# A change to a kernel

A Trainium2 kernel in raw Bass. Each change is traced through the code before it is run; then its result is given, and at the end why.

## The inputs

From the reference program:

~~~python
D_MODEL = 1024
BATCH = 1
SEQ = 256
DEPTH = 2
GRID_W = 64
CTX_LEN = 256
N_MIXERS = 3
D_FF = 2816
N_MOD = 9
EPS = 1e-6
SSD_D_INNER = 2 * D_MODEL
SSD_HEAD_DIM = 64
SSD_N_HEADS = SSD_D_INNER // SSD_HEAD_DIM
SSD_N_GROUPS = 4
SSD_D_STATE = 128
SSD_CONV_W = 5
SSD_CHUNK = 128
SSD_GN = SSD_N_GROUPS * SSD_D_STATE
SSD_CONV_DIM = SSD_D_INNER + 2 * SSD_GN
SSD_IN_DIM = SSD_D_INNER + SSD_CONV_DIM + 2 * SSD_N_HEADS
POOL_WINDOWS = (2, 4, 8, 16)
POOL_GROUPS = 4
POOL_GROUP_DIM = D_MODEL // POOL_GROUPS
HY_ORDER = 2
HY_SHORT_W = 3
HY_EMB_DIM = 33
HY_BANDS = (HY_EMB_DIM - 1) // 2
HY_FILTER_HIDDEN = 64
HY_MAX_DECAY = math.log(1e-2) / 0.3
HY_MIN_DECAY = math.log(1e-2) / 1.5
D_MIX = D_MODEL
HEAD_DIM = 64
N_Q_HEADS = 8
N_KV_HEADS = 2
GQA_GROUP = N_Q_HEADS // N_KV_HEADS
D_ATTN = N_Q_HEADS * HEAD_DIM
D_KV = N_KV_HEADS * HEAD_DIM
WINDOW = 128
ATT_BLOCK = 128
N_BUCKETS = 32
MAX_DISTANCE = 128
D_CONV = D_MIX // 4
CONV_WIDTH = 3
D_SGU = D_MIX // 4
SGU_GROUPS = 4
def setup_inputs(seed=0):
    out = dict(first_inputs(seed))
    for name, value in second_inputs(seed + 1).items():
        if name != "x":
            out[name + "_2"] = value
    return out
def setup_inputs(seed=0):
    import zlib
    import numpy as np
    out = dict(_drawn_inputs(seed))
    spreads = {}
    factors = {'ctx': 3.204,
     'ssd_conv_b': 5.695,
     'ssd_d': 4.73,
     'ssd_norm_g': 3.448,
     'pool_b': 6.861,
     'norm1_g_2': 5.423,
     'norm2_g_2': 8.0,
     'q_norm_g_2': 8.0,
     'k_norm_g_2': 8.0,
     'attn_sink_2': 7.869,
     'sgu_b_2': 8.0,
     'out_norm_g_2': 6.158}
    for name, (base, spread) in spreads.items():
        noise = np.random.default_rng([zlib.crc32(name.encode()), seed]).standard_normal(out[name].shape)
        drawn = base * np.exp(spread * noise) if base else spread * noise
        out[name] = __import__('jax').numpy.asarray(drawn.astype(out[name].dtype))
    for name, factor in factors.items():
        out[name] = (out[name] * factor).astype(out[name].dtype)
    return out
~~~

## The kernel

This version passes the check below. Parts that the changes do not touch are left out, as marked.

~~~python
from contextlib import ExitStack
import concourse.bass as bass
from concourse import mybir
F32 = mybir.dt.float32
U32 = mybir.dt.uint32
ACT = mybir.ActivationFunctionType
ALU = mybir.AluOpType
AX_X = mybir.AxisListType.X
P = 128
D = 1024
KB = D // P
T = 256
TT = T // P
# ... lines 14 to 16 left out
RING = 6
TILE = 2048
H, HD, G, N = 32, 64, 4, 128
D_INNER = H * HD
XB = D_INNER // P
CONV_W = 5
Q = 128
NCH = T // Q
# ... lines 25 to 27 left out
PH, TOPK, KEYS = 8, 16, 128
PICKS = PH * TOPK
# ... lines 30 to 37 left out
def consumed(stage, i):
    return BASE[stage] + i + 1
ADA = [("ada_w", 0, 3, 6, 0, 2), ("ada_w", 1, 0, 6, 0, 0), ("ada_w", 1, 6, 3, 0, 0), ("w_ada2", 0, 0, 6, 2, 0), ("w_ada2", 1, 0, 6, 2, 0)]
# ... lines 41 to 57 left out
def program(nc, A, stop=None):
    ctx = ExitStack()
    with ctx:
# ... lines 61 to 65 left out
        hT = sb("hT", [P, KB, T])
        u = sb("u", [P, KB, T])
        sq = sb("sq", [P, KB, T])
# ... lines 69 to 73 left out
        ones = sb("ones", [P, P])
# ... lines 75 to 82 left out
        mod0c = sb("mod0c", [P, 72])
# ... lines 84 to 93 left out
        arena = sb("arena", [P, AREA])
        psum = ctx.enter_context(nc.psum_tensor("psum", [P, 8, 512], F32))
        def at(off, *dims):
            n = 1
            for d in dims:
                n *= d
            assert off + n <= AREA, (off, dims)
            v = arena[:, off:off + n]
            if len(dims) == 1:
                return v
            names = "abcde"[:len(dims)]
            return v.rearrange(f"p ({' '.join(names)}) -> p {' '.join(names)}",
                               **{k: d for k, d in zip(names, dims)})
        def col(name, i, n=1):
            return cols[:, COLS[name][0] + i:COLS[name][0] + i + n]
# ... lines 109 to 111 left out
        asum = at(14336, 8, D)
        asum2 = at(22528, 3, D)
# ... lines 114 to 116 left out
        xtok = at(10240, NCH, D_INNER)
        btok = at(14336, NCH, G * N)
        xw = at(15360, 2, D_INNER)
        h_first = at(19456, 2, D_INNER)
# ... lines 121 to 129 stand in the diff
        diff = at(27544, NCH, 64)
        eal = at(27672, NCH, 64)
        wdt = at(27800, NCH, 64)
        dtw = at(25112, 3, T)[0:64]
        exp_a = sb("exp_a", [64, 1])
        cbm = at(25112, NCH, 2, 512)
        grstd = xw[:, 0, 0:1024].rearrange("p (a b) -> p a b", a=4)
# ... lines 137 to 148 left out
        AO = 3072
# ... lines 150 to 153 left out
        vtok = at(AO + 7936, TT, P)
        prob = at(AO + 8192, HEADS, T)
        probT = at(AO + 10240, HEADS, 2, P)
        small = at(AO + 12288, 8, HEADS)
        zpad = at(AO + 12352, 2, T + 2)
        cacc = at(AO + 12868, 2, T)
        vc = at(AO + 13380, 2, T)
        vrs = at(AO + 13892, 2, T)
        vntok = at(AO + 14404, TT, T)
        ors = at(AO + 14916, 3, T)
        gq8 = at(AO + 15684, 1)
# ... lines 165 to 174 stand in the diff
        PO = AO + 20480
        topv = at(PO, 16, TOPK)
        topf = at(PO + 256, 16, TOPK)
        dtop = at(PO + 512, 16, TOPK)
        bestv = at(PO + 768, PH, TOPK)
# ... lines 180 to 184 left out
        gate = at(PO + 1536, TT, PICKS)
        dots = at(PO + 1792, TT, PICKS)
        wexp = at(PO + 2048, TT, PICKS)
        dots16 = at(PO + 2304, TOPK)
        w16 = at(PO + 2320, TOPK)
        gsum = at(PO + 2336, 2, PH)
        gsub = at(PO + 2352, PH, TOPK)
        topi = sb("topi", [P, 16, TOPK], U32)
# ... lines 193 to 202 left out
        weights_consumed = sem("weights_consumed")
# ... lines 204 to 215 left out
        mods_ready = sem("mods_ready")
# ... lines 217 to 222 left out
        u_ready = sem("u_ready")
# ... lines 224 to 239 left out
        xw_ready = sem("xw_ready")
        state_done = sem("state_done")
        state_added = sem("state_added")
        cb_done = sem("cb_done")
        cbm_ready = sem("cbm_ready")
        xdt_ready = sem("xdt_ready")
        bc_done = sem("bc_done")
        seg_ready = sem("seg_ready")
        expseg_ready = sem("expseg_ready")
        expbc_ready = sem("expbc_ready")
        m_ready = sem("m_ready")
        eoff_ready = sem("eoff_ready")
        y_done = sem("y_done")
# ... lines 253 to 305 left out
        eidx_ready = sem("eidx_ready")
# ... lines 307 to 310 left out
        dots_saved = sem("dots_saved")
        dots_ready = sem("dots_ready")
# ... lines 313 to 318 left out
        NORMS = [
            (xT, col("norm_g", 0, 8), modcol(mod0, 0), modcol(mod0, 1), (x_in, 16), 1),
            (hT, col("norm_g", 0, 8), modcol(mod0c, 0), modcol(mod0c, 1), (h_in_sem, 16), 1),
# ... lines 322 to 335 left out
        FFN_GATE = [modcol(mod0, 2), modcol(mod0c, 2), modcol(mod0, 8), modcol(mod1, 2), modcol(mod1, 8)]
        FFN_DST = [xT, hT, xT, xT, xT]
        def u_done(n):
            return 8 * (n if n <= FINAL else n - 1)
        def place(h):
            return (h % 2) * (HEADS // 2) + h // 2
        def bank(b, off=0, n=512):
            return psum[:, b, off:off + n]
        def h_state(d, second):
            if not second:
                return h_first[:, d, :]
# ... lines 347 to 352 stand in the diff
            loaded = [0]
            def load(src, a, b):
                n = loaded[0]
                loaded[0] += 1
                if n >= RING:
                    sp.wait_ge(weights_consumed, n - RING + 1)
# ... lines 359 to 366 left out
            def load_ffn(n, l, f):
# ... lines 368 to 376 left out
                name, layer, group, count, _, _ = ADA[n]
                ada = rows_of(A[name][layer])
                if n == 2:
                    sp.wait_ge(weights_consumed, consumed("ssd_out", 7))
# ... lines 381 to 383 left out
                first = loaded[0]
                with sp.Fori(0, (FFN_ITERS - 3) // 2, 1) as it:
                    for j in range(6):
                        slot = (first + j) % RING
                        sp.wait_ge(weights_consumed, it * 6 + (first + j - RING + 1))
# ... lines 389 to 394 left out
                        sp.dma_start(dst, src).then_inc(weights_in[slot], 16)
                        if j < count:
                            sp.wait_ge(ada_step, it * ADA_STEPS[n] + (ADA_BASE[n] - ADA_STEPS[n] + ada_last(n, j)))
# ... lines 398 to 428 left out
        def _(pe):
            taken = [0]
# ... lines 431 to 435 left out
            def mm(out, lhsT, rhs, start, stop, shared=False):
                return nc.tensor.matmul(out, lhsT, rhs, start=start, stop=stop, skip_group_check=shared)
            def transpose(out, in_):
                return nc.tensor.transpose(out, in_, ident[0:in_.shape[0], 0:in_.shape[0]])
            def ada_rows(groups):
                for g in groups:
                    for i in range(4):
                        w = tile().rearrange("p (k n) -> p k n", k=2)
                        for k in range(2):
                            for half in range(2):
                                ins = mm(psum[0:2, 2 * g + half, :], silu_c[:, 2 * i + k, 0:2], w[:, k, half * 512:(half + 1) * 512],
                                         i == 0 and k == 0, i == 3 and k == 1)
                        ins.then_inc(weights_consumed, 1)
# ... lines 449 to 453 left out
            def ada_sums(n):
                count = ADA[n][3] + ADA[n][5]
# ... lines 456 to 467 stand in the diff
            def ffn(n):
                base = n * FFN_ITERS
                src = u
                def half(w, out):
                    w = w.rearrange("p (k n) -> p k n", k=KB)
                    for b in range(2):
                        for k in range(KB):
                            ins = mm(out[:, b * T:(b + 1) * T], w[:, k, b * P:(b + 1) * P], src[:, k, :], k == 0, k == KB - 1)
                    ins.then_inc(weights_consumed, 1)
                def down(w, s, first, last):
                    w = w.rearrange("p (f n) -> p f n", f=2)
                    for f in range(2):
                        for d in range(KB):
                            ins = mm(bank(d // 2, (d % 2) * T, T), w[:, f, d * P:(d + 1) * P],
                                     hid[:, s, f * T:(f + 1) * T], first and f == 0 and d % 2 == 0, last and f == 1, True)
                    ins.then_inc(weights_consumed, 1)
                def slot(i):
                    return wring[:, i % RING, :]
# ... lines 486 to 492 stand in the diff
                down(tile(), 0, True, False)
# ... lines 494 to 497 left out
                w0 = taken[0]
                with pe.Fori(0, (FFN_ITERS - 3) // 2, 1) as it:
                    for j in range(2):
                        for k in range(3):
                            i = w0 + 3 * j + k
                            if k == 2:
                                pe.wait_ge(hid_ready, it * 2 + (base + 3 + j))
                            pe.wait_ge(weights_in[i % RING], it * 16 + 16 * (i // RING + 1))
# ... lines 506 to 512 left out
            def project(stage, i, count, evicted, before, src, kb, width):
# ... lines 514 to 516 left out
                for b in range((width + P - 1) // P):
                    m = min(P, width - b * P)
                    for k in range(kb):
                        ins = mm(psum[0:m, i % 4, b * T:(b + 1) * T], w[:, k, b * P:b * P + m], src[:, k, :],
                                 k == 0, k == kb - 1)
                ins.then_inc(weights_consumed, 1)
# ... lines 523 to 525 left out
            ada_rows((0, 1))
            norm_sums(0)
# ... lines 528 to 537 stand in the diff
                n = 21 if lat else 11
                for i in range(n):
# ... lines 540 to 563 left out
            def ssd_states(k, c):
                pe.wait_ge(xw_ready, k + 1)
                if k == 0:
                    pe.wait_ge(proj_evicted, 11)
                elif k == 4:
# ... lines 569 to 572 left out
                    pe.wait_ge(tok_evicted, 10 if k == 0 else 20)
                for g in range(G):
# ... lines 575 to 581 stand in the diff
                ssd_states(k, first_chunk(d) if i == 0 else 1 - first_chunk(d))
            norm_sums(3)
# ... lines 584 to 588 left out
            for c in range(NCH):
                for g in range(G):
                    ins = mm(bank(4 + c, g * P, P), xbc[:, 16 + g, c * P:c * P + P], xbc[:, 20 + g, c * P:c * P + P],
                             True, True)
            ins.then_inc(cb_done, 1)
# ... lines 594 to 607 stand in the diff
                c, jb, d = BATCHES[b]
                pe.wait_ge(m_ready, b + 1)
                pe.wait_ge(eoff_ready, b + 1)
                pe.wait_ge(xdt_ready, 2 * c + d + 1)
                t = c * 8 + jb
                if d == 0 and t >= 2:
                    pe.wait_ge(y_evicted, t - 1)
                state = h_state(d, c != first_chunk(d))
# ... lines 616 to 628 stand in the diff
            for g in range(G):
                for k in range(4):
                    ins = mm(bank(g // 2, (g % 2) * T, T), ones[:], z[:, 4 * g + k, :], k == 0, k == 3)
# ... lines 632 to 636 left out
            norm_sums(4)
            ffn(2)
# ... lines 639 to 647 stand in the diff
            for g in range(4):
                for b in range(2):
                    for k in range(2):
                        ins = mm(bank(g, b * T, T), w[:, g, k, b * P:(b + 1) * P], pooled[:, 2 * g + k, :], k == 0, k == 1)
            ins.then_inc(weights_consumed, 1)
            norm_sums(7)
            ffn(4)
            norm_sums(FINAL)
            pe.wait_ge(std_ready, FINAL + 1)
            ada_sums(4)
# ... lines 658 to 661 left out
            for l in range(2):
                norm_sums(9 + 2 * l)
                pe.wait_ge(u_ready, u_done(10 + 2 * l))
# ... lines 665 to 736 left out
                pe.wait_ge(u_ready, u_done(11 + 2 * l))
# ... lines 738 to 751 left out
                ins.then_inc(weights_consumed, 1)
# ... lines 753 to 759 left out
        def _(act):
            def f(out, in_, fn, **kw):
                return nc.scalar.activation(out, in_, fn, **kw)
            act.dma_start(xT[:], A["xT"]).then_inc(x_in, 16)
            act.dma_start(hT[:], A["hT"]).then_inc(h_in_sem, 16)
            act.dma_start(rowp[:], A["sgu_b"]).then_inc(rows_in, 16)
            act.dma_start(sink[:], A["sink"].unsqueeze(0).to_broadcast([P, 2, HEADS])).then_inc(rows_in, 16)
            act.wait_ge(cols_in, 16)
            f(silu_c[:, :, 0], col("c", 0, 8), ACT.Silu).then_inc(silu_c_ready, 1)
            f(silu_c[:, :, 1], col("c_ctx", 0, 8), ACT.Silu).then_inc(silu_c_ready, 1)
            f(silu_c[:, :, 2], col("c2", 0, 8), ACT.Silu).then_inc(silu_c_ready, 1)
            f(exp_a[:], cols[0:64, COLS["a_log"][0]:COLS["a_log"][0] + 1], ACT.Exp).then_inc(act_step, 1)
            def norm(n):
                src, _, shift, _, (ready, value), _ = NORMS[n]
                act.wait_ge(ready, value)
                if n:
                    act.wait_ge(ms_ready, n)
                f(sq[:], src[:], ACT.Square).then_inc(sq_ready, 1)
                act.wait_ge(ms_ready, n + 1)
                f(std[:], bank(7, 0, T), ACT.Sqrt, scale=1.0 / D, bias=eps[:, 0:1]).then_inc(std_ready, 1)
                if n == FINAL:
                    return
                for k in range(KB):
                    act.wait_ge(un_ready, u_done(n) + k + 1)
                    f(u[:, k, :], u[:, k, :], ACT.Identity, bias=shift[:, k:k + 1]).then_inc(u_ready, 1)
            def ffn(n):
                base = n * FFN_ITERS
                name = f"ffn{n}"
                def silu(i, wait_tile, wait_hid):
                    act.wait_ge(weights_consumed, wait_tile)
# ... lines 790 to 803 left out
            def ssd_project(lat):
                name = "proj_lat" if lat else "proj_ctx"
                act.wait_ge(weights_consumed, consumed(name, 0))
# ... lines 807 to 815 left out
                for i in range(nconv):
                    t = 10 * lat + i
                    act.wait_ge(weights_consumed, consumed(name, 1 + i))
# ... lines 819 to 822 left out
                    if i == 0:
                        act.wait_ge(negabs_ready, lat + 1)
                        f(dtw[:, 0, :], dtw[:, 0, :], ACT.Exp).then_inc(expabs_ready, 1)
# ... lines 826 to 828 left out
                for i in range(8 if lat else 0):
                    act.wait_ge(weights_consumed, consumed(name, 13 + i))
# ... lines 831 to 833 left out
                f(diff[:], diff[:], ACT.Exp).then_inc(decay_ready, 1)
                f(eal[:], bank(6, 384, 128).rearrange("p (a b) -> p a b", a=NCH), ACT.Exp).then_inc(decay_ready, 1)
            norm(2)
            ssd_project(0)
            norm(3)
# ... lines 839 to 849 stand in the diff
            f(grstd, psum[:, 0:2, :].rearrange("p a (b c) -> p (a b) c", b=2), ACT.Sqrt, scale=1.0 / 512, bias=eps[:, 0:1]) \
                .then_inc(gstd_ready, 1)
            norm(4)
            ffn(2)
            norm(5)
            ffn(3)
            norm(6)
            norm(7)
            ffn(4)
            norm(FINAL)
            act.wait_ge(bias_in, 16)
            for l in range(2):
                norm(9 + 2 * l)
                for i in range(8):
                    act.wait_ge(weights_consumed, consumed(f"w_in{l}", i))
                    f(proj[:, 2 * i:2 * i + 2, :], bank(i % 4).rearrange("p (a b) -> p a b", a=2), ACT.Identity) \
                        .then_inc(win_evicted, 1)
                    if i == 2:
                        act.wait_ge(win_evicted, 8 * l + 3)
                        f(sq[:, 0:5, :], proj[:, 0:5, :], ACT.Square).then_inc(qksq_ready, 1)
# ... lines 870 to 877 left out
                for n in range(TT):
# ... lines 879 to 886 left out
                    f(small[:, 3, :], small[:, 3, :], ACT.Exp).then_inc(pexp_ready, 1)
                act.wait_ge(heads_ready, 2 * l + 2)
                act.wait_ge(pv_evicted, 2 * l + 2)
                f(sq[:], merged, ACT.Square).then_inc(osq_ready, 1)
# ... lines 891 to 894 left out
                norm(10 + 2 * l)
                for i in range(8):
                    act.wait_ge(weights_consumed, consumed(f"wq{l}", i))
                    f(qT[:, 2 * i:2 * i + 2, :], bank(i % 4).rearrange("p (a b) -> p a b", a=2), ACT.Identity) \
                        .then_inc(wq_evicted, 1)
                for t in range(TT):
                    if t == 0:
# ... lines 902 to 908 stand in the diff
                    f(gsub, gsub, ACT.Exp).then_inc(gexp_ready, 1)
                for t in range(TT):
                    act.wait_ge(dots_ready, 2 * l + t + 1)
                    f(wexp[:, t, :], dots[:, t, :], ACT.Gelu).then_inc(gelu_ready, 1)
        @block.vector
        def _(dve):
            steps = [0]
            v = nc.vector
            def tick(ins):
                ins.then_inc(dve_step, 1)
                steps[0] += 1
                return ins
            def settle():
                dve.wait_ge(dve_step, steps[0])
            def tt(out, a, b, op):
                return v.tensor_tensor(out, a, b, op)
            def stt(out, a, s, b, op0, op1):
                return v.scalar_tensor_tensor(out=out, in0=a, scalar=s, in1=b, op0=op0, op1=op1)
            def ts(out, a, s1, s2=None, op0=ALU.mult, op1=None):
                return v.tensor_scalar(out, a, s1, s2, op0, op1) if op1 is not None else v.tensor_scalar(out, a, s1, None, op0)
# ... lines 929 to 933 left out
            v.memset(gsum[0:1, 0, 0:1], 0.0).then_inc(rows_free, SLOTS)
            v.memset(gsum[0:1, 0, 1:2], 0.0).then_inc(ada_step, ADA_FREE)
            def mods_first(groups, n):
                for g in groups:
                    dve.wait_ge(weights_consumed, consumed("ada0", 4 * g + 3))
# ... lines 939 to 942 left out
                tick(tt(mod0[:, lo:hi], ps[:, lo:hi, 0], col("ada_b0", lo, hi - lo), ALU.add))
                tt(mod0c[:, lo:hi], ps[:, lo:hi, 1], col("ada_b0", lo, hi - lo), ALU.add).then_inc(mods_ready, 1)
            def mods(n):
                name, layer, group, count, _, also = ADA[n]
# ... lines 947 to 954 stand in the diff
                dve.wait_ge(ready, value)
                if n == FINAL:
                    dve.wait_ge(std_ready, n + 1)
                    dve.wait_ge(ms_ready, n + 1)
                    tick(v.reciprocal(rstd[:], std[:]))
                    settle()
                    for k in range(KB):
                        ins = stt(xT[:, k, :], xT[:, k, :], col("final_g", k), rstd[:], ALU.mult, ALU.mult)
                    ins.then_inc(x_ready, 1)
                    return
                dve.wait_ge(mods_ready, mods_count)
                tick(stt(gscale[:, n, :], scale, 1.0, g, ALU.add, ALU.mult))
                dve.wait_ge(std_ready, n + 1)
                tick(v.reciprocal(rstd[:], std[:]))
                settle()
                if n == 3:
                    dve.wait_ge(weights_consumed, consumed("proj_ctx", 10))
                for k in range(KB):
                    stt(u[:, k, :], src[:, k, :], gscale[:, n, k:k + 1], rstd[:], ALU.mult, ALU.mult).then_inc(un_ready, 1)
            def ffn(n):
                base = n * FFN_ITERS
                name = f"ffn{n}"
                def product(i, wait_tile, wait_silu, wait_down):
                    dve.wait_ge(weights_consumed, wait_tile)
                    dve.wait_ge(silu_ready, wait_silu)
                    tt(hid[:, i % 2, :], sg[:, i % 2, :], bank(6 + i % 2), ALU.mult).then_inc(hid_ready, 1)
                if n == 0:
                    dve.wait_ge(mods_ready, 2)
                tick(ts(hgate[:, n, :], FFN_GATE[n], 0.5))
                _, _, _, count, vec, also = ADA[n]
# ... lines 985 to 993 left out
                with dve.Fori(0, ADA_TURNS, 1) as it:
                    dve.wait_ge(ada_step, it * ADA_STEPS[n] + ADA_BASE[n])
                    v.tensor_copy(cpair[:], silu_c[:, bass.ds(it * 2, 2), :]).then_inc(cpair_set, 1)
                    dve.wait_ge(cpair_set, it + (ADA_TURNS * n + 1))
                    for j in range(2):
                        product(3 + j, it * 6 + consumed(name, 9 + 3 * j), it * 2 + (base + 4 + j), None)
                        for t in range(3 * j, min(3 * j + 3, count)):
                            dve.wait_ge(ada_in[t], it * 16 + 16 * (slot_uses[t] + 1))
                            for k in range(2):
                                for which in range(1 + (t < also)):
                                    if k and not which:
                                        dve.wait_ge(ada_step, it * ADA_STEPS[n] + (ADA_BASE[n] + ada_last(n, t) - 1 - (t < also)))
# ... lines 1006 to 1008 left out
                dve.wait_ge(weights_consumed, consumed(name, 32))
# ... lines 1010 to 1015 left out
            mods_first((0, 1), 1)
# ... lines 1017 to 1027 stand in the diff
            def softplus(lat):
                val, dt, a = dt64[:, 0, :], dt64[:, 1, :], dt64[:, 2, :]
# ... lines 1030 to 1036 left out
                tick(ts(r, e, 2.0, op0=ALU.add))
# ... lines 1038 to 1055 left out
                ts(a, dt, exp_a[:, 0:1], -1.0, ALU.mult, ALU.mult).then_inc(dt_ready, 1)
# ... lines 1057 to 1082 left out
            def sums(lat):
# ... lines 1084 to 1086 left out
                v.tensor_copy(da_tok.rearrange("p a b -> p (a b)"), bank(6, 0, 256)).then_inc(da_evicted, 1)
# ... lines 1088 to 1092 left out
                tt(diff, tot, acum, ALU.subtract).then_inc(diff_ready, 1)
            def tokens(lat):
                sums(lat)
                for i in range(10):
                    g, c = i // 2, i % 2
                    dve.wait_ge(tok_done, 10 * lat + i + 1)
                    dst = xtok[:, c, 512 * g:512 * g + 512] if g < 4 else btok[:, c, :]
                    v.tensor_copy(dst, bank(4 + i % 2)).then_inc(tok_evicted, 1)
                dve.wait_ge(decay_ready, 2 * lat + 2)
                dve.wait_ge(tok_evicted, 10 * lat + 10)
# ... lines 1103 to 1110 stand in the diff
            psum_state = psum[:, 0:4, :].rearrange("p a b -> p (a b)")
# ... lines 1112 to 1118 stand in the diff
                dve.wait_ge(state_done, k + 1)
                if first:
# ... lines 1121 to 1130 left out
            norm(3)
# ... lines 1132 to 1135 left out
                    dve.wait_ge(ms_ready, 4)
                states(4 + d, d, first_chunk(d), h_state(d, True), h_first[:, d, :], False)
# ... lines 1138 to 1162 stand in the diff
                dve.wait_ge(y_done, b + 1)
                for j in range(2):
                    blk = 2 * jb + j
# ... lines 1166 to 1186 stand in the diff
            tt(xbc[:, 8:16, :], xbc[:, 8:16, :], z[:, 8:16, :], ALU.mult).then_inc(gated_ready, 1)
            dve.wait_ge(gstd_ready, 1)
            tick(v.reciprocal(grstd, grstd))
            settle()
            for k in range(XB):
                ins = stt(xbc[:, k, :], xbc[:, k, :], col("ssd_ng", k), grstd[:, k // 4, :], ALU.mult, ALU.mult)
            ins.then_inc(gnorm_ready, 1)
            for i in range(8):
                dve.wait_ge(weights_consumed, consumed("ssd_out", i))
# ... lines 1196 to 1199 left out
            norm(4)
            ffn(2)
            norm(5)
# ... lines 1203 to 1210 stand in the diff
            for g in range(4):
                ug = u[:, 2 * g:2 * g + 2, :].rearrange("p a (r c) -> p (a r) c", r=4)
# ... lines 1213 to 1241 left out
                of = o.rearrange("p a r c -> p a (r c)")
                tick(tt(of, of, rcnt[:, g:g + 1, :].to_broadcast([P, 2, T]), ALU.mult))
# ... lines 1244 to 1249 stand in the diff
            settle()
            for k in range(KB):
                ins = stt(xT[:, k, :], pooled[:, k, :], mod1[:, 40 + k:41 + k], xT[:, k, :], ALU.mult, ALU.add)
            ins.then_inc(x_ready, 1)
            norm(7)
            ffn(4)
            norm(FINAL)
            mods(4)
# ... lines 1258 to 1260 left out
            tt(sgw.rearrange("p a g t -> p (a g) t"), sgw.rearrange("p a g t -> p (a g) t"),
               tri[:, :].unsqueeze(1).to_broadcast([P, 8, P]), ALU.mult).then_inc(sgw_ready, 1)
            def top16(vals, idx, src, spare, n):
                for i in range(n):
                    ins = v.max(out=vals[:, i, 0:8], in_=src[:, i, :])
                tick(ins)
                settle()
                for i in range(n):
                    v.max_index(out=idx[:, i, 0:8], in_max=vals[:, i, 0:8], in_values=src[:, i, :])
                    ins = v.match_replace(out=spare[:, i, :], in_to_replace=vals[:, i, 0:8], in_values=src[:, i, :], imm_value=-3.0e38)
                tick(ins)
                settle()
                for i in range(n):
                    ins = v.max(out=vals[:, i, 8:16], in_=spare[:, i, :])
                tick(ins)
                settle()
                for i in range(n):
                    ins = v.max_index(out=idx[:, i, 8:16], in_max=vals[:, i, 8:16], in_values=spare[:, i, :])
                tick(ins)
                settle()
            def attend(l):
# ... lines 1282 to 1351 left out
                v.memset(gsum[:, 0, :], 0.0).then_inc(heads_ready, 1)
# ... lines 1353 to 1356 left out
                for k in range(8):
                    g = 0 if k < 4 else 1 + (k - 4) // 2
                    ins = stt(merged[:, k, :], merged[:, k, :], col("out_g", 8 * l + k), ors[:, g, :], ALU.mult, ALU.mult)
                ins.then_inc(merged_ready, 1)
                for i in range(4):
                    dve.wait_ge(weights_consumed, consumed(f"w_out{l}", i))
                    for b in range(2):
# ... lines 1364 to 1372 stand in the diff
                        tv[:, :, 1, :].unsqueeze(2).to_broadcast([P, PH, TOPK, TOPK]), ALU.add))
# ... lines 1374 to 1379 stand in the diff
                settle()
                geb = ge.rearrange("p (a m) -> p a m", m=TOPK)
                ge4 = ge.rearrange("p (h k m) -> p h k m", h=PH, k=TOPK)
                tmpb = tmp.rearrange("p (a m) -> p a m", m=TOPK)
                tmp4 = tmp.rearrange("p (h k m) -> p h k m", h=PH, k=TOPK)
                dt4 = dtop.rearrange("p (h two) m -> p h two m", two=2)
                for half, (where, found) in enumerate(((posf, e1), (jrem, e2))):
                    tick(tt(geb, where.unsqueeze(2).to_broadcast([P, PICKS, TOPK]),
                            thr[:, half:half + 1, :].to_broadcast([P, PICKS, TOPK]), ALU.is_ge))
                    settle()
                    if half == 0:
                        tick(v.tensor_reduce(isum, geb, AX_X, ALU.add))
                    tick(tt(tmp4, ge4, dt4[:, :, half, :].unsqueeze(2).to_broadcast([P, PH, TOPK, TOPK]), ALU.mult))
                    settle()
                    tick(v.tensor_reduce(found, tmpb, AX_X, ALU.add))
                    if half == 0:
                        tick(stt(jrem, isum, -float(TOPK), posf, ALU.mult, ALU.add))
                    settle()
                tick(stt(e1, e1, float(KEYS), e2, ALU.mult, ALU.add))
                settle()
                v.tensor_copy(eidx[:, t, :], e1).then_inc(eidx_ready, 1)
                dve.wait_ge(gexp_ready, 2 * l + t + 1)
                tick(v.tensor_reduce(gsum[:, 0, :], gsub, AX_X, ALU.add))
                settle()
                tick(v.reciprocal(gsum[:, 1, :], gsum[:, 0, :]))
                settle()
# ... lines 1406 to 1422 stand in the diff
                tick(tt(wexp[:, t, :], wexp[:, t, :], gate[:, t, :], ALU.mult))
                tick(v.memset(yacc, 0.0))
                settle()
                with dve.Fori(0, PH, 1) as it:
                    v.tensor_copy(w16, wexp[:, t, bass.ds(it * TOPK, TOPK)]).then_inc(dots_saved, 1)
                    dve.wait_ge(dots_saved, it + (32 * l + 16 + 8 * t + 1))
                    for j in range(TOPK):
                        dve.wait_ge(row_in[j], it * 16 + 16 * (head0 + 1))
                        dve.wait_ge(rows_free, it * TOPK + (SLOTS + TOPK * head0 + j - 1))
                        stt(yacc[:, j % 2, :], rows[:, j, :], w16[:, j:j + 1], yacc[:, j % 2, :], ALU.mult, ALU.add) \
                            .then_inc(rows_free, 1)
                    dve.wait_ge(rows_free, it * TOPK + (SLOTS + TOPK * (head0 + 1)))
                tt(ytok[:, t, :], yacc[:, 0, :], yacc[:, 1, :], ALU.add).then_inc(ytok_ready, 1)
                dve.wait_ge(ytok_ready, 2 * l + t + 1)
            for l in range(2):
                norm(9 + 2 * l)
                attend(l)
# ... lines 1440 to 1449 stand in the diff
                    dve.wait_ge(yt_done, 2 * l + t + 1)
                    for k in range(KB):
# ... lines 1452 to 1455 left out
        def _(pool):
# ... lines 1457 to 1462 left out
            each(g.memset(ones[:], 1.0))
# ... lines 1464 to 1468 left out
            for i, (step, base) in enumerate(((TOPK, 0), (1, -TOPK))):
                each(g.iota(thr[:, i, :], pattern=[[step, TOPK]], base=base, channel_multiplier=0,
                            allow_small_or_imprecise_dtypes=True))
            each(g.memset(gate_in[:], 0.0))
# ... lines 1473 to 1479 stand in the diff
            pool.dma_start(rcnt, A["rcnt"].unsqueeze(0).to_broadcast([P, 4, T])).then_inc(rcnt_in, 16)
            pool.wait_ge(x_ready, 7)
# ... lines 1482 to 1486 left out
            pool.wait_ge(brow_out, 16)
# ... lines 1488 to 1494 stand in the diff
                        for q in range(4):
                            n = head0 * 4 + hh * 4 + q
                            pool.wait_ge(gate_passed, it * 8 + (n + 1))
                            pool.wait_ge(stage_set, it * 2 + (head0 + hh + 1))
                            pool.wait_ge(rows_free, it * (2 * TOPK) + ((head0 + hh) * TOPK + 4 * q + 4))
                            g.tensor_tensor(gate_out[:], gate_in[:], gate_in[:], ALU.add).then_inc(gate_passed, 1)
                            for j in range(4 * q, 4 * q + 4):
                                pool.indirect_dma_start(out=rows[:, j, :], out_offset=None, in_=A[table],
                                                        in_offset=bass.IndirectOffsetOnAxis(ap=istage[:, hh, j:j + 1], axis=0)) \
# ... lines 1504 to 1512 left out
    I = {k: np.asarray(v) for k, v in inputs.items()}
# ... lines 1514 to 1568 left out
~~~

## The check

Each version is built for the chip and then run in the instruction-level simulator with its race detector on. The run must end, and the outputs must be finite and agree with the reference within bounds. A version can fail by a data race, a semaphore race, a deadlock, NaN or inf, wrong values, a read of memory that it has not written, or a refusal by the build. The simulator fills memory that was never written with NaN and refuses most reads of bytes that still belong to an earlier tile.

## Change 1, to the kernel above

~~~diff
--- before.py
+++ after.py
@@ -121,9 +121,9 @@
         h_second = u[:, :, :].rearrange("p a b -> p (a b)")
         h_second_b = sq[:, :, :].rearrange("p a b -> p (a b)")
         raw = at(23552, 3, 2, T + CONV_W - 1)
-        decay = at(23552, 2, 512)
+        decay = at(23552, 3, 512)
         hflat = hT[:, :, :].rearrange("p a b -> p (a b)")
-        eoff = hflat[:, 0:1024].rearrange("p (a b) -> p a b", a=2)
+        eoff = hflat[:, 0:1536].rearrange("p (a b) -> p a b", a=3)
         dt64 = hflat[0:64, 1024:2048].rearrange("p (a b) -> p a b", a=4)
         da_tok = at(27160, 4, 64)
         acum = at(27416, NCH, 64)
@@ -165,10 +165,10 @@
         vsq = at(AO + 15700, 2, T)
         rows = at(AO, SLOTS, D)
         qT = at(AO, 16, T)
-        score = at(AO + 4096, TT, 16, KEYS)
-        rep = at(AO + 8192, 16, KEYS)
-        cand = at(AO + 10240, PH, TOPK, TOPK)
-        rep2 = at(AO + 12288, PH, TOPK * TOPK)
+        score = [at(AO + 4096, 16, KEYS), u[:, :, :].rearrange("p a b -> p (a b)").rearrange("p (a b) -> p a b", a=16)]
+        rep = sq[:, :, :].rearrange("p a b -> p (a b)").rearrange("p (a b) -> p a b", a=16)
+        rep2 = sq[:, :, :]
+        cand = hT[:, :, :].rearrange("p h (a b) -> p h a b", a=TOPK)
         h2tok = at(AO + 16384, TT, D)
         yacc = at(AO + 18432, 2, D)
         ytok = h2tok
@@ -347,6 +347,10 @@
             return h_second if d == 0 else h_second_b
         def first_chunk(d):
             return 0 if d == 0 else 1
+        def xdt(c, d):
+            return xw[:, d, :] if c == 0 else xtok[:, d, :]
+        ADA_BANK = (5, 5, 5, 6, 7)
+        BC_BANK = (0, 1, 4)
         block = ctx.enter_context(nc.Block())
         @block.sync
         def _(sp):
@@ -456,12 +460,12 @@
                 pe.wait_ge(ada_step, ADA_BASE[n + 1])
                 for a in range(count):
                     for b in range(KB):
-                        ins = mm(bank(7, KB * a + b, 1), (asum2 if n == 2 else asum)[:, a, b * P:(b + 1) * P], ones[:, 0:1], True, True)
+                        ins = mm(bank(ADA_BANK[n], KB * a + b, 1), (asum2 if n == 2 else asum)[:, a, b * P:(b + 1) * P], ones[:, 0:1], True, True)
                 ins.then_inc(ada_summed, 1)
             def norm_sums(n):
                 pe.wait_ge(sq_ready, n + 1)
-                if n in (1, 2, 7, 9):
-                    pe.wait_ge(mods_ready, {1: 3, 2: 4, 7: 6, 9: 7}[n])
+                if n == 9:
+                    pe.wait_ge(mods_ready, 7)
                 for k in range(KB):
                     ins = mm(bank(7, 0, T), ones[:], sq[:, k, :], k == 0, k == KB - 1)
                 ins.then_inc(ms_ready, 1)
@@ -486,7 +490,8 @@
                 pe.wait_ge(u_ready, u_done(FFN_NORM[n] + 1))
                 half(tile(), bank(4))
                 half(tile(), bank(6))
-                first = taken[0]
+                if n in (1, 4):
+                    pe.wait_ge(mods_ready, {1: 3, 4: 6}[n])
                 half(tile(), bank(5))
                 half(tile(), bank(7))
                 pe.wait_ge(hid_ready, base + 1)
@@ -528,10 +533,9 @@
             ada_rows((2,))
             pe.wait_ge(mods_ready, 2)
             ffn(0)
+            norm_sums(1)
             ada_sums(0)
-            norm_sums(1)
             ffn(1)
-            ada_sums(1)
             def ssd_project(lat):
                 stage = "proj_lat" if lat else "proj_ctx"
                 pe.wait_ge(u_ready, u_done(4 if lat else 3))
@@ -575,7 +579,9 @@
                     ins = mm(bank(g), btok[:, c, g * N:(g + 1) * N], xw[:, k % 2, g * 512:(g + 1) * 512], True, True)
                 ins.then_inc(state_done, 1)
             norm_sums(2)
+            ada_sums(1)
             ssd_project(0)
+            pe.wait_ge(mods_ready, 4)
             ssd_tokens(0)
             for k in range(4):
                 d, i = k // 2, k % 2
@@ -594,14 +600,16 @@
             BATCHES = [(c, jb, d) for c in range(NCH) for jb in range(H // 4) for d in range(2)]
             def running_sums(b):
                 c, jb, d = BATCHES[b]
-                if b < 2:
+                if b < 3:
                     pe.wait_ge(state_added, 6)
+                    if b == 2:
+                        pe.wait_ge(cbm_ready, 2)
                 else:
-                    pe.wait_ge(seg_ready, b - 1)
-                    pe.wait_ge(expbc_ready, b - 1)
+                    pe.wait_ge(seg_ready, b - 2)
+                    pe.wait_ge(expbc_ready, b - 2)
                 for i in range(4):
                     h = 32 * d + 4 * jb + i
-                    ins = mm(bank(b % 2, i * P, P), da_tok[:, 2 + c, h:h + 1].to_broadcast([P, P]),
+                    ins = mm(bank(BC_BANK[b % 3], i * P, P), da_tok[:, 2 + c, h:h + 1].to_broadcast([P, P]),
                              (tri, trisuf)[d][:], True, True)
                 ins.then_inc(bc_done, 1)
             def outputs(b):
@@ -616,13 +624,14 @@
                 for i in range(4):
                     h = 4 * jb + i
                     out = psum[64 * (h % 2):64 * (h % 2) + 64, 2 + t % 2, (i // 2) * P:(i // 2 + 1) * P]
-                    mm(out, xw[:, d, h * HD:(h + 1) * HD], decay[:, b % 2, i * P:(i + 1) * P], d == 0 and i < 2, False, True)
-                    ins = mm(out, state[:, h * HD:(h + 1) * HD], eoff[:, b % 2, i * P:(i + 1) * P], False, d == 1, True)
+                    mm(out, xdt(c, d)[:, h * HD:(h + 1) * HD], decay[:, b % 3, i * P:(i + 1) * P], d == 0 and i < 2, False, True)
+                    ins = mm(out, state[:, h * HD:(h + 1) * HD], eoff[:, b % 3, i * P:(i + 1) * P], False, d == 1, True)
                 ins.then_inc(y_done, 1)
             running_sums(0)
+            running_sums(1)
             for b in range(len(BATCHES)):
-                if b + 1 < len(BATCHES):
-                    running_sums(b + 1)
+                if b + 2 < len(BATCHES):
+                    running_sums(b + 2)
                 outputs(b)
             pe.wait_ge(y_evicted, 16)
             pe.wait_ge(gsq_ready, 1)
@@ -639,9 +648,7 @@
             norm_sums(5)
             ffn(3)
             norm_sums(6)
-            pe.wait_ge(u_ready, u_done(7))
             ada_sums(2)
-            pe.wait_ge(mods_ready, 5)
             ada_sums(3)
             w = tile().rearrange("p (g k n) -> p g k n", g=4, k=2)
             pe.wait_ge(pooled_ready, 4)
@@ -839,11 +846,11 @@
             ssd_project(1)
             for b in range(NCH * (H // 4) * 2):
                 act.wait_ge(bc_done, b + 1)
-                if b >= 2:
-                    act.wait_ge(y_done, b - 1)
+                if b >= 3:
+                    act.wait_ge(y_done, b - 2)
                 act.wait_ge(seg_ready, b + 1)
-                f(eoff[:, b % 2, :], bank(b % 2), ACT.Exp).then_inc(expbc_ready, 1)
-                f(decay[:, b % 2, :], decay[:, b % 2, :], ACT.Exp).then_inc(expseg_ready, 1)
+                f(eoff[:, b % 3, :], bank(BC_BANK[b % 3]), ACT.Exp).then_inc(expbc_ready, 1)
+                f(decay[:, b % 3, :], decay[:, b % 3, :], ACT.Exp).then_inc(expseg_ready, 1)
             act.wait_ge(gated_ready, 2)
             f(z[:], xbc[:, 0:XB, :], ACT.Square).then_inc(gsq_ready, 1)
             act.wait_ge(gms_ready, 1)
@@ -902,7 +909,7 @@
                         act.wait_ge(keys_done, l + 1)
                     else:
                         act.wait_ge(weights_consumed, consumed(f"keys{l}", 0))
-                    f(score[:, t].rearrange("p a b -> p (a b)"),
+                    f(score[t].rearrange("p a b -> p (a b)"),
                       psum[:, 4 * t:4 * t + 4, :].rearrange("p a b -> p (a b)"), ACT.Identity).then_inc(score_ready, 1)
                 for t in range(TT):
                     act.wait_ge(gsub_ready, 2 * l + t + 1)
@@ -947,8 +954,8 @@
                 out, b = {"ada_w": ((mod0, mod1)[layer][:], f"ada_b{layer}"), "w_ada2": (mod2[:, layer, :], f"ada_b2_{layer}")}[name]
                 dve.wait_ge(ada_summed, n + 1)
                 if also:
-                    tick(tt(mod0c[:, KB * group:KB * (group + also)], bank(7, KB * count, KB * also), col(b, KB * group, KB * also), ALU.add))
-                tt(out[:, KB * group:KB * (group + count)], bank(7, 0, KB * count), col(b, KB * group, KB * count), ALU.add) \
+                    tick(tt(mod0c[:, KB * group:KB * (group + also)], bank(ADA_BANK[n], KB * count, KB * also), col(b, KB * group, KB * also), ALU.add))
+                tt(out[:, KB * group:KB * (group + count)], bank(ADA_BANK[n], 0, KB * count), col(b, KB * group, KB * count), ALU.add) \
                     .then_inc(mods_ready, 1)
             def norm(n):
                 src, g, _, scale, (ready, value), mods_count = NORMS[n]
@@ -1017,11 +1024,11 @@
             norm(0)
             mods_first((2,), 2)
             ffn(0)
+            norm(1)
             mods(0)
-            norm(1)
             ffn(1)
+            norm(2)
             mods(1)
-            norm(2)
             tick(v.memset(raw[:, :, :, 0:2], 0.0))
             tick(v.memset(raw[:, :, :, 2 + T:], 0.0))
             settle()
@@ -1103,8 +1110,8 @@
                 dve.wait_ge(da_evicted, lat + 1)
                 tick(tt(wdt, diff, da_tok[:, 0:2, :], ALU.mult))
                 settle()
-            def weigh(slot, c, w):
-                return tt(xw[:, slot, :].rearrange("p (h q) -> p h q", h=H), xtok[:, c, :].rearrange("p (h q) -> p h q", h=H),
+            def weigh(out, c, w):
+                return tt(out.rearrange("p (h q) -> p h q", h=H), xtok[:, c, :].rearrange("p (h q) -> p h q", h=H),
                           w.unsqueeze(2).to_broadcast([P, H, HD]), ALU.mult)
             def heads3(a):
                 return a.rearrange("p (h q) -> p h q", h=H)
@@ -1112,7 +1119,7 @@
             def states(k, d, c, dst, src, first):
                 if k >= 2:
                     dve.wait_ge(state_done, k - 1)
-                weigh(k % 2, c, wdt[:, c, 32 * d:32 * d + 32]).then_inc(xw_ready, 1)
+                weigh(xw[:, k % 2, :], c, wdt[:, c, 32 * d:32 * d + 32]).then_inc(xw_ready, 1)
                 if not first:
                     tick(tt(heads3(dst), heads3(src), eal[:, c, 32 * d:32 * d + 32].unsqueeze(2).to_broadcast([P, H, HD]), ALU.mult))
                     settle()
@@ -1138,25 +1145,25 @@
             dve.wait_ge(cb_done, 1)
             for c in range(NCH):
                 for d, m in enumerate((tri, trisuf)):
-                    tick(tt(cbm[:, c, d, :].rearrange("p (g l) -> p g l", g=G), bank(4 + c).rearrange("p (g l) -> p g l", g=G),
-                            m[:, :].unsqueeze(1).to_broadcast([P, G, P]), ALU.mult))
-            settle()
+                    tt(cbm[:, c, d, :].rearrange("p (g l) -> p g l", g=G), bank(4 + c).rearrange("p (g l) -> p g l", g=G),
+                       m[:, :].unsqueeze(1).to_broadcast([P, G, P]), ALU.mult).then_inc(cbm_ready, 1)
+            dve.wait_ge(cbm_ready, 4)
             BATCHES = [(c, jb, d) for c in range(NCH) for jb in range(H // 4) for d in range(2)]
             def segments(b):
                 c, jb, d = BATCHES[b]
                 dve.wait_ge(bc_done, b + 1)
-                if b >= 2:
-                    dve.wait_ge(y_done, b - 1)
+                if b >= 3:
+                    dve.wait_ge(y_done, b - 2)
                 for i in range(4):
                     h = 32 * d + 4 * jb + i
-                    ins = ts(decay[:, b % 2, i * P:(i + 1) * P], bank(b % 2, i * P, P), acum[:, c, h:h + 1], 0.0,
+                    ins = ts(decay[:, b % 3, i * P:(i + 1) * P], bank(BC_BANK[b % 3], i * P, P), acum[:, c, h:h + 1], 0.0,
                              ALU.subtract, ALU.min)
                 ins.then_inc(seg_ready, 1)
             def weights(b):
                 c, jb, d = BATCHES[b]
                 dve.wait_ge(expseg_ready, b + 1)
                 g = jb // 2
-                tt(decay[:, b % 2, :].rearrange("p (i l) -> p i l", i=4), decay[:, b % 2, :].rearrange("p (i l) -> p i l", i=4),
+                tt(decay[:, b % 3, :].rearrange("p (i l) -> p i l", i=4), decay[:, b % 3, :].rearrange("p (i l) -> p i l", i=4),
                    cbm[:, c, d, g * P:(g + 1) * P].unsqueeze(1).to_broadcast([P, 4, P]), ALU.mult).then_inc(m_ready, 1)
             def skip(b):
                 c, jb, d = BATCHES[b]
@@ -1166,21 +1173,21 @@
                     y = xbc[:, blk, c * P:(c + 1) * P]
                     ins = stt(y, y, col("ssd_d", blk), bank(2 + (c * 8 + jb) % 2, j * P, P), ALU.mult, ALU.add)
                 ins.then_inc(y_evicted, 1)
-            for b, (c, jb, d) in enumerate(BATCHES):
-                if jb == 0:
-                    if c == 0:
-                        dve.wait_ge(state_done, 6)
-                    elif d == 0:
-                        weights(b - 1)
-                        skip(b - 1)
-                        dve.wait_ge(y_done, 16)
-                    weigh(d, c, da_tok[:, c, 32 * d:32 * d + 32]).then_inc(xdt_ready, 1)
+            dve.wait_ge(state_done, 6)
+            for c in range(NCH):
+                for d in range(2):
+                    if c:
+                        dve.wait_ge(xdt_ready, 2 * c + d)
+                    weigh(xdt(c, d), c, da_tok[:, c, 32 * d:32 * d + 32]).then_inc(xdt_ready, 1)
+            for b in range(len(BATCHES)):
                 segments(b)
-                if b not in (0, 16):
-                    weights(b - 1)
-                if b >= 2 and b != 17 and BATCHES[b - 2][2] == 1:
-                    skip(b - 2)
+                if b >= 3 and BATCHES[b - 3][2] == 1:
+                    skip(b - 3)
+                if b >= 2:
+                    weights(b - 2)
+            weights(30)
             weights(31)
+            skip(29)
             skip(31)
             dve.wait_ge(y_evicted, 16)
             tt(xbc[:, 0:8, :], xbc[:, 0:8, :], z[:, 0:8, :], ALU.mult).then_inc(gated_ready, 1)
@@ -1203,8 +1210,6 @@
             ffn(3)
             norm(6)
             dve.wait_ge(u_ready, u_done(7))
-            mods(2)
-            mods(3)
             dve.wait_ge(rcnt_in, 16)
             tick(v.memset(vpad, 0.0))
             settle()
@@ -1244,6 +1249,8 @@
                 settle()
                 tt(pooled[:, 2 * g:2 * g + 2, :], of, u[:, 2 * g:2 * g + 2, :], ALU.subtract).then_inc(pooled_ready, 1)
                 dve.wait_ge(pooled_ready, g + 1)
+            mods(2)
+            mods(3)
             dve.wait_ge(weights_consumed, consumed("pool", 0))
             for k in range(KB):
                 tick(ts(pooled[:, k, :], bank(k // 2, (k % 2) * T, T), col("pool_b", k), col("pool_scale", k), ALU.add, ALU.mult))
@@ -1364,9 +1371,9 @@
                         k = 2 * i + b
                         ins = stt(xT[:, k, :], bank(i, b * T, T), mod2[:, l, 16 + k:17 + k], xT[:, k, :], ALU.mult, ALU.add)
                 ins.then_inc(x_ready, 1)
-            def choose(l, t):
+            def candidates(l, t):
                 dve.wait_ge(score_ready, 2 * l + t + 1)
-                top16(topv, topi, score[:, t], rep, 16)
+                top16(topv, topi, score[t], rep, 16)
                 tick(v.tensor_copy(topf, topi[:]))
                 tv = topv.rearrange("p (h two) k -> p h two k", two=2)
                 tick(tt(cand, tv[:, :, 0, :].unsqueeze(3).to_broadcast([P, PH, TOPK, TOPK]),
@@ -1374,6 +1381,8 @@
                 settle()
                 tick(v.tensor_copy(dtop[:, :, 0:1], topf[:, :, 0:1]))
                 tick(tt(dtop[:, :, 1:], topf[:, :, 1:], topf[:, :, 0:TOPK - 1], ALU.subtract))
+                settle()
+            def choose(l, t):
                 top16(bestv, posi[:].rearrange("p (h k) -> p h k", h=PH), cand.rearrange("p h a b -> p h (a b)"), rep2, PH)
                 tt(gsub, bestv, bestv[:, :, 0:1].to_broadcast([P, PH, TOPK]), ALU.subtract).then_inc(gsub_ready, 1)
                 tick(v.tensor_copy(posf, posi[:]))
@@ -1406,17 +1415,18 @@
                 tick(tt(gate[:, t, :].rearrange("p (h k) -> p h k", h=PH), gsub,
                         gsum[:, 1, :].unsqueeze(2).to_broadcast([P, PH, TOPK]), ALU.mult))
                 settle()
-            def expert_dots(l, t):
-                head0 = 32 * l + 8 * t
-                with dve.Fori(0, PH, 1) as it:
+            def expert_dots(l, t, first, last):
+                head0 = 32 * l + 8 * t + first
+                with dve.Fori(0, last - first, 1) as it:
                     for j in range(TOPK):
                         dve.wait_ge(row_in[j], it * 16 + 16 * (head0 + 1))
                         v.tensor_tensor_reduce(out=rows[:, j, :], in0=rows[:, j, :], in1=h2tok[:, t, :], scale=1.0, scalar=0.0,
                                                op0=ALU.mult, op1=ALU.add, accum_out=dots16[:, j:j + 1]).then_inc(rows_free, 1)
                     dve.wait_ge(rows_free, it * TOPK + (SLOTS + TOPK * (head0 + 1)))
-                    v.tensor_copy(dots[:, t, bass.ds(it * TOPK, TOPK)], dots16).then_inc(dots_saved, 1)
-                    dve.wait_ge(dots_saved, it + (32 * l + 8 * t + 1))
-                v.memset(gsum[:, 0, :], 0.0).then_inc(dots_ready, 1)
+                    v.tensor_copy(dots[:, t, bass.ds(it * TOPK + first * TOPK, TOPK)], dots16).then_inc(dots_saved, 1)
+                    dve.wait_ge(dots_saved, it + (head0 + 1))
+                if last == PH:
+                    v.memset(gsum[:, 0, :], 0.0).then_inc(dots_ready, 1)
             def expert_sum(l, t):
                 head0 = 32 * l + 16 + 8 * t
                 dve.wait_ge(gelu_ready, 2 * l + t + 1)
@@ -1440,10 +1450,13 @@
                 norm(10 + 2 * l)
                 dve.wait_ge(h2t_done, l + 1)
                 v.tensor_copy(h2tok.rearrange("p a b -> p (a b)"), psum[:, 4:8, :].rearrange("p a b -> p (a b)")).then_inc(h2t_ready, 1)
-                for t in range(TT):
-                    choose(l, t)
-                for t in range(TT):
-                    expert_dots(l, t)
+                candidates(l, 0)
+                choose(l, 0)
+                candidates(l, 1)
+                expert_dots(l, 0, 0, PH // 2)
+                choose(l, 1)
+                expert_dots(l, 0, PH // 2, PH)
+                expert_dots(l, 1, 0, PH)
                 for t in range(TT):
                     expert_sum(l, t)
                 for t in range(TT):
@@ -1473,7 +1486,7 @@
             for b in range(NCH * (H // 4) * 2):
                 c, jb = b // 16, (b // 2) % 8
                 pool.wait_ge(expbc_ready, b + 1)
-                e = eoff[:, b % 2, :].rearrange("p (i l) -> p i l", i=4)
+                e = eoff[:, b % 3, :].rearrange("p (i l) -> p i l", i=4)
                 g.tensor_tensor(e, e, xbc[:, 20 + jb // 2, c * P:(c + 1) * P].unsqueeze(1).to_broadcast([P, 4, P]), ALU.mult) \
                     .then_inc(eoff_ready, 1)
             pool.wait_ge(x_ready, 4)
@@ -1488,7 +1501,8 @@
             pool.dma_start(bias_t, bass.AP(A["bias_scratch"].tensor, 0, [[1, P], [BSTEP, HEADS], [1, T]])).then_inc(bias_in, 16)
             def gather(l, table, t, phase):
                 head0 = 32 * l + 8 * phase
-                pool.wait_ge(eidx_ready, 2 * l + 2)
+                pool.wait_ge(eidx_ready, 2 * l + t + 1)
+                pool.wait_ge(weights_consumed, consumed(f"keys{l}", 0))
                 with pool.Fori(0, PH // 2, 1) as it:
                     for hh in range(2):
                         g.tensor_copy(istage[:, hh, :], eidx[:, t, bass.ds(it * (2 * TOPK) + hh * TOPK, TOPK)]).then_inc(stage_set, 1)
~~~

### Trace

1. Hunks in order.
- `decay` and `eoff` go from 2 to 3 slots.
- `score[1]`, `rep`, `rep2` and `cand` move to `u`, `sq` and `hT`.
- `xdt`, `ADA_BANK` and `BC_BANK` are new.
- ADA sums leave bank 7; the `mods_ready` waits in `norm_sums` go, and one appears in `ffn`.
- `norm_sums(1)` precedes `ada_sums(0)`; `ada_sums(1)` follows `norm_sums(2)`.
- The SSD output loop runs three deep on banks 0, 1, 4.
- Waits before `ada_sums(2)` and `ada_sums(3)` go.
- `mods(2)` and `mods(3)` move behind pooling.
- `choose` is split, `expert_dots` takes a head range, and `gather` waits per token tile.

2. Extents. `decay` covers 23552 to 25088, below `cbm` at 25112; it lies on dead `raw`. `eoff` slot 2 is `hflat` 1024:1536, over `dt64`. Could `dt64` still be live? Its first overwrite by ACT needs `bc_done` 3, and PE's first running sum waits `state_added` 6, which DVE gives after its softplus work; PE reads of dt lie earlier in PE order. Closed.

3. Bank 4 for batch 2. Its previous content is the C·B product for c=0. PE waits `cbm_ready` 2 when b == 2; DVE increments in order (c,d) = (0,0), (0,1), so value 2 means both reads of bank 4 are finished. Bank 5 is not in `BC_BANK`. The printed code has one incrementer, total 4, matching `wait_ge(cbm_ready, 4)`.

4. Slot reuse at depth 3. For batch b the previous user is b-3. PE waits `seg_ready` b-2 and `expbc_ready` b-2, both meaning batch b-3 was read out of PSUM. DVE and ACT wait `y_done` b-2, meaning outputs(b-3) read `decay` and `eoff`. ACT reads a bank only after `seg_ready` b+1, so DVE and ACT never share it. The Trainium skill's PSUM page says two engines on one bank and quadrant collide even read against read; here they are ordered.

5. Deadlock over the pipeline?
- Start: PE issues sums 0, 1, then 2 (cbm only), then outputs(0), needing `m_ready` 1. DVE runs segments 0, 1, 2, then weights(0). Fine.
- Middle, b=10: segments(10) needs `y_done` 8, batch 7, whose weights(7) ran at iteration 9. Sums(10) follow outputs(7) on PE; fine.
- outputs(8) has t=4 and needs `y_evicted` 3, skip(5), done at iteration 8 before weights(6). Fine.
- End: skip runs for batches 1 to 27 at b=4 to 30, then 29 and 31: 16 increments. outputs(30), t=15, needs 14 and skip(27) is the fourteenth. weights(30) and weights(31) follow the loop. Closed.

6. `xdt`. For c=0 it writes `xw`, after `state_done` 6. For c=1,d=0 it reads `xtok[:,1]` and writes `xtok[:,0]`; the wait `xdt_ready` 2 covers both readers of slot 0. For d=1 the wait is 3 and the multiply is elementwise in place with identical patterns. PE reads `xtok` only in outputs, behind `xdt_ready` 2c+d+1. Closed.

7. ADA 0 and 1. `ada_sums(0)` writes bank 5 after ffn(0), whose last hidden products were awaited by PE. ffn(1) writes banks 4 and 6, then waits `mods_ready` 3 before bank 5. DVE runs norm(1), mods(0), ffn(1); norm(1) needs count 1. `ada_sums(1)` uses bank 5, and PE waits `mods_ready` 4 before tokens, which use banks 4 and 5; `ssd_project` uses banks `i % 4`. Does DVE norm(2) need `mods_ready` 4, which would now hang? Its row of `NORMS` is left out; ADA[0] supplies all of mod0 groups 3 to 8 and mod0c groups 3 and 4, while ADA[1] supplies mod1, so the printed data need is 3.

8. ADA 2 and 3. Banks 5 and 6 are distinct, so dropping `mods_ready` 5 is harmless, and bank 7 no longer needs the u wait. ffn(4) writes bank 6 before its `mods_ready` 6 wait: does that hit mods(3)'s read? ffn(4) first waits `u_ready` from norm(7), which follows mods(3) on DVE. Closed.

9. Pooling now writes `vpad` and `pooled` with no wait for `ada_summed`, while PE may read `asum` (14336 to 22528) and `asum2` (22528 to 25600). The pool buffers' offsets are left out. `rcnt` is loaded around `x_ready` 4 or later, while ADA sums may still be unread, so at least that one should lie elsewhere. No printed overlap.

10. Expert buffers. `rows` spans 3072 to 19456, over `qT` and `score[0]`. The gather for t=0 may now start after `eidx_ready` 2l+1. `score[0]` was read by DVE before that increment; `qT` is covered by the added `weights_consumed` keys wait. `score[1]` is in `u`: ACT writes it after the keys, and banks 4 to 7 had to be freed from the h2 transposes first. `rep` and `rep2` share `sq`, but are used in turn with settles. `cand` in `hT` is 8 by 256; choose(0) finishes it before candidates(1).

11. choose(1) runs while rows for t=0 land. It writes `ge` and `tmp`, whose definitions are left out; other printed scratch is at PO = 23552 and up, outside `rows`. `dtop` of t=1 is untouched by the dots between.

12. Counts. Heads 0 to 3 then 4 to 7: `head0` = 32l+8t+first gives `dots_saved` 1 to 4, then 5 to 8, then 9 to 16; the sums continue at 17. `row_in` and `rows_free` use the same `head0`, and the store offset adds `first * TOPK`. `dots_ready` rises once per t. ACT's exp for t=1 precedes its Gelu waits, and choose(1) precedes the last dots, so no cycle arises. Pool's phase 1 needs `eidx_ready` 2l+2, which DVE gives after only four heads already gatherable. Closed.

13. No printed line yields a fault. The riskiest new access is the row gather landing during choose(1); the moves of `score[1]`, rep and cand out of `rows`, with the added keys wait, close the visible part. Remaining doubt sits in the hidden offsets of `ge`, `tmp` and the pool buffers. The forecast is a pass.

Verdict before the run: it passes the check (chance of passing: 74 in 100).

### Result

The version passed the check.

## Why change 1 passed

A near version failed with a data race:

~~~text
RaceCondition: Single-core race (core 0)
WRITE(arena) without proper synchronization with prior op READ(arena) which is PE instruction #4675, but this WRITE is only synchronized with PE instructions through #4674. The current op is SDMA packets on SWDGE queue 0 (qPoolDynamic) engines 0,1,2,3,4,5,6,7,8,9,10,11,12,13,14,15 (#6 on engine 0).
Prior Instruction I-4711 :  PE Matmult out=[dt.float32@psum_set+2048:[[4096, 128], [1, 128]]] in=[dt.float32@wring_set+8192:[[12288, 128], [1, 128]], dt.float32@arena_set+3200:[[27930, 128], [1, 128]]] start_tensor_calc=True stop_tensor_calc=True tile_size=(128, 128) tile_position=(0, 0) 
[cut]
~~~

From that version to this one:

~~~diff
--- before.py
+++ after.py
@@ -1503,4 +1503,5 @@
                 head0 = 32 * l + 8 * phase
                 pool.wait_ge(eidx_ready, 2 * l + t + 1)
+                pool.wait_ge(weights_consumed, consumed(f"keys{l}", 0))
                 with pool.Fori(0, PH // 2, 1) as it:
                     for hh in range(2):
~~~

The change lets Pool gather rows for t=0 as soon as `eidx_ready` reaches 2l+1, where it formerly needed 2l+2. `rows` and `qT` both start at `AO` = 3072, so the first gathered row covers `qT` columns.

`eidx_ready` 2l+1 follows from `score_ready` 2l+1, and for t=0 ACT waits only `keys_done`. That proves the first half of the key scores finished, not the second. Formerly 2l+2 implied `score_ready` 2l+2, which ACT gives for t=1 only after `consumed(f"keys{l}", 0)`.

The near version lacked exactly that Pool wait. Its message names a PE matmul reading `arena_set+3200`, which is 3072+128, the second token half of `qT[:, 0, :]`, and writing `psum_set+2048`, which is bank 4, a t=1 score bank. The SWDGE write was ordered only through #4674, likely the end of the t=0 part, while #4675 still read `qT`.

The line `pool.wait_ge(weights_consumed, consumed(f"keys{l}", 0))` orders the gather after both halves. The deciding rule, that a DMA overwrite must be synchronized with the earlier compute-engine reads of its bytes, comes from the message; the overlap comes from the code.

`score[0]` also lies under `rows`, but DVE reads it before raising `eidx_ready`. `score[1]`, `rep`, `rep2` and `cand` moved off the arena, so choose(1) may run beside the gathers.

On a chip. No chip run of this version is shown, and a pass in the simulator leaves that open.

The trace in hindsight. The forecast was right. Step 10 decided it: it found `rows` over `qT` and `score[0]` and named the added keys wait as cover for `qT`. It did not spell out that the exposed reads are the t=1 score matmuls. Step 1 overstates two hunks: `ADA_BANK[4]` is still 7, so `ada_sums(4)` stays on bank 7, and `norm_sums` keeps its `mods_ready` wait for n == 9. Neither slip touches the forecast. Steps 7, 9 and 11 rested on left-out lines: the `NORMS` row of norm 2, the offsets of `vpad` and `pooled`, and those of `ge` and `tmp`. The pass settles these for the simulator's run. The recounts in steps 5 and 12 hold: 14 skips in the loop plus two make 16, and `dots_saved` runs 1 to 4, 5 to 8, 9 to 16 for l=0.

To carry over. When a wait for the last tile is relaxed to one per tile and the freed writer overwrites a buffer shared by all tiles, check that the remaining waits still reach the last tile's reader of every overlaid buffer.
